# A change to a kernel

A Trainium2 kernel in raw Bass. Each change is traced through the code before it is run; then its result is given, and at the end why.

## The inputs

From the reference program:

~~~python
D_MODEL = 1024
BATCH = 1
SEQ = 1024
DEPTH = 1
CHUNK = 64
Q_BLOCK = 128
CONV_WIDTH = 512
CONV_GROUPS = 8
CONV_K = 3
MLA_HEADS = 4
QK_NOPE = 128
QK_ROPE = 64
QK_HEAD = QK_NOPE + QK_ROPE
V_HEAD = 128
Q_LORA = 384
KV_LORA = 256
MLA_WIDTH = MLA_HEADS * V_HEAD
ROPE_THETA = 10000.0
MIX_WIDTH = CONV_WIDTH + MLA_WIDTH
IN_PROJ = 3 * CONV_WIDTH + Q_LORA + KV_LORA + QK_ROPE
N_EXPERTS = 32
TOP_K = 4
D_FF = 1024
SWIGLU_LIMIT = 7.0
SWIGLU_ALPHA = 1.702
EPS = 1e-6
kernel_name = "hymba_conv_mla_moe_streaming_block"
_drawn_inputs = setup_inputs
def setup_inputs(seed: int = 0) -> dict:
    key = jax.random.key(seed)
    ks = jax.random.split(key, 18)
    def nrm(k, shape, scale):
        return jax.random.normal(k, shape, jnp.float32) * scale
    def gain(k, shape):
        return 1.0 + 0.02 * jax.random.normal(k, shape, jnp.float32)
    L = DEPTH
    return {
        "x": nrm(ks[0], (BATCH, SEQ, D_MODEL), 1.0),
        "norm_mix": gain(ks[1], (L, D_MODEL)),
        "w_in": nrm(ks[2], (L, D_MODEL, IN_PROJ), D_MODEL ** -0.5),
        "conv_w": nrm(ks[3], (L, CONV_K, CONV_WIDTH), CONV_K ** -0.5),
        "q_norm": gain(ks[4], (L, Q_LORA)),
        "w_uq": nrm(ks[5], (L, Q_LORA, MLA_HEADS * QK_HEAD), Q_LORA ** -0.5),
        "kv_norm": gain(ks[6], (L, KV_LORA)),
        "w_ukv": nrm(ks[7], (L, KV_LORA, MLA_HEADS * (QK_NOPE + V_HEAD)), KV_LORA ** -0.5),
        "q_head_norm": gain(ks[8], (L, QK_HEAD)),
        "k_head_norm": gain(ks[9], (L, QK_HEAD)),
        "w_o": nrm(ks[10], (L, MIX_WIDTH, D_MODEL), MIX_WIDTH ** -0.5),
        "norm_ffn": gain(ks[11], (L, D_MODEL)),
        "w_router": nrm(ks[12], (L, D_MODEL, N_EXPERTS), D_MODEL ** -0.5),
        "b_router": nrm(ks[13], (L, N_EXPERTS), 0.01),
        "w_gate_up": nrm(ks[14], (L, N_EXPERTS, D_MODEL, 2 * D_FF), D_MODEL ** -0.5),
        "b_gate_up": nrm(ks[15], (L, N_EXPERTS, 2 * D_FF), 0.02),
        "w_down": nrm(ks[16], (L, N_EXPERTS, D_FF, D_MODEL), D_FF ** -0.5),
        "b_down": nrm(ks[17], (L, N_EXPERTS, D_MODEL), 0.02),
    }
def setup_inputs(seed=0):
    import zlib
    import numpy as np
    out = dict(_drawn_inputs(seed))
    spreads = {}
    factors = {'q_norm': 5.887,
     'kv_norm': 4.949,
     'q_head_norm': 7.746,
     'k_head_norm': 8.0,
     'b_gate_up': 16.595,
     'b_down': 19.199,
     'norm_ffn': 4.252,
     'b_router': 5.422}
    for name, (base, spread) in spreads.items():
        noise = np.random.default_rng([zlib.crc32(name.encode()), seed]).standard_normal(out[name].shape)
        drawn = base * np.exp(spread * noise) if base else spread * noise
        out[name] = __import__('jax').numpy.asarray(drawn.astype(out[name].dtype))
    for name, factor in factors.items():
        out[name] = (out[name] * factor).astype(out[name].dtype)
    return out
~~~

## The kernel

This version passes the check below. Parts that the changes do not touch are left out, as marked.

~~~python
from contextlib import ExitStack, contextmanager
import numpy as np
import concourse.bass as bass
from concourse import mybir
ALU = mybir.AluOpType
ACT = mybir.ActivationFunctionType
AX_X = mybir.AxisListType.X
F32 = mybir.dt.float32
BF16 = mybir.dt.bfloat16
I32 = mybir.dt.int32
U32 = mybir.dt.uint32
P = 128
SEQ, D = 1024, 1024
NT = SEQ // P
KD = D // P
CONV, TAPS = 512, 3
NF = CONV // P
HEADS, NOPE, ROPE, VH = 4, 128, 64, 128
HALF = ROPE // 2
QKH = NOPE + ROPE
QL, KVL = 384, 256
LOW = QL + KVL + ROPE
IN_PROJ = 3 * CONV + LOW
QW, KVW = HEADS * QKH, HEADS * (NOPE + VH)
NCQ, NCKV = QL // P, KVL // P
E, TOPK, FF = 32, 4, 1024
LIMIT, ALPHA = 7.0, 1.702
EPS = 1e-6
THETA = 10000.0
CHUNK = 64
SCALE = 1.0 / QKH ** 0.5
NEG = -3.0e38
SLOTS = 160
G = SLOTS // 32
Q = P // 32
QD = D // Q
MAX_TILES = E + (SEQ * TOPK - E) // SLOTS
LEVELS = -(-SEQ // SLOTS)
GROUP = 6
GROUPS = -(-(MAX_TILES + 1) // GROUP)
TABLE = 68
WIDTHS = [P, 132, 136, 141, 146, 152, SLOTS]
PIECES = 12
PIECE = 2048
NC = FF // P
ROUTE = 6
def constants():
    tok = np.arange(SEQ, dtype=np.float32).reshape(NT, P)
    inv = (np.float32(THETA) ** (-np.arange(HALF, dtype=np.float32) / np.float32(HALF))).astype(np.float32)
    ang = (tok[:, :, None] * inv[None, None, :]).astype(np.float32)
    cos = np.cos(ang).astype(np.float32).transpose(1, 0, 2).reshape(P, NT * HALF)
    sin = np.sin(ang).astype(np.float32).transpose(1, 0, 2).reshape(P, NT * HALF)
    p = np.arange(P, dtype=np.float32)[:, None]
    lane = p % 32 + 32 * np.arange(G, dtype=np.float32)[None, :]
    parts = {
        "ident": np.eye(P, dtype=np.float32),
        "before": (p < np.arange(P, dtype=np.float32)[None, :]).astype(np.float32),
        "ones": np.ones((P, P), np.float32),
        "slot": np.tile(np.arange(SLOTS, dtype=np.float32), (P, 1)),
        "cos": cos, "sin": sin, "nsin": -sin,
        "expert": np.tile(np.arange(E, dtype=np.float32), (P, 1)),
        "pad": -Q * (SEQ + lane),
        "padq": Q * (SEQ + lane) + p // 32,
        "tokp": p,
        "tokq": Q * p,
        "tilebase": np.tile(np.arange(NT, dtype=np.float32) * P * Q, (P, 1)),
        "eps": np.full((P, 1), EPS, np.float32),
    }
    at, where = 0, {}
    for name, a in parts.items():
        where[name] = (at, a.shape[1])
        at += a.shape[1]
    return np.ascontiguousarray(np.concatenate(list(parts.values()), 1).astype(np.float32)), where
def attention_steps():
    steps = []
    units = NT * HEADS
    for n in range(units + 2):
# ... lines 78 to 80 left out
        if n >= 2:
            steps.append(("PV", n - 2))
        if h == 0 and i > 1:
            steps.append(("WO", 2 * (i - 2) + 1))
        if h == 2 and i > 1:
            steps.append(("HT", i - 2))
        if h == 2 and i:
            steps.append(("OT", i - 1))
        if h == 3 and i > 1:
            steps.append(("RT", i - 2))
        if h == 3 and i:
            steps.append(("WO", 2 * (i - 1)))
        if 0 < n <= units:
# ... lines 94 to 96 left out
def tiles(eng, body):
    body(0, True, False)
    with eng.Fori(1, NT - 1) as i:
        body(i, False, False)
    body(NT - 1, False, True)
@contextmanager
def expert_tiles(eng, used):
    with eng.Fori(0, GROUPS * GROUP, GROUP) as first:
        with eng.If(first < used):
            with eng.Fori(first, first + GROUP) as t:
                yield t
class Chain:
    def __init__(self, eng, sem, wait=None):
        self.wait, self.sem, self.base, self.n = wait or eng.wait_ge, sem, 0, 0
    def at(self, base):
        self.base, self.n = base, 0
    def link(self, ins):
        self.n += 1
        ins.then_inc(self.sem, 1)
        self.wait(self.sem, self.base + self.n)
def mid(ap, n):
    return ap.rearrange("p (o n) -> p o n", o=1).to_broadcast([ap.shape[0], n, ap.shape[1]])
def last(ap, n):
    return ap.rearrange("p (n o) -> p n o", o=1).to_broadcast([ap.shape[0], ap.shape[1], n])
def build(nc, I, out):
    consts_np, where = constants()
    NCONST = consts_np.shape[1]
    consts_dram = nc.inline_tensor(consts_np, name="shape_constants").ap()
    ctx = ExitStack()
    with ctx:
        def sb(name, shape, dt=F32):
            return ctx.enter_context(nc.sbuf_tensor(name, shape, dt))
        def sem(name):
            return ctx.enter_context(nc.semaphore(name))
        consts = sb("consts", [P, NCONST])
        K = {n: consts[:, a:a + w] for n, (a, w) in where.items()}
# ... lines 133 to 144 left out
        psum = ctx.enter_context(nc.psum_tensor("psum", [P, 8 * 512], F32))
        bank = [psum[:, b * 512:(b + 1) * 512] for b in range(8)]
        AREA = 51190
        area = sb("area", [P, AREA])
        def view(off, *dims):
            n = int(np.prod(dims))
            assert off + n <= AREA, (off, n)
            v = area[:, off:off + n]
            if len(dims) == 2:
                return v.rearrange("p (a b) -> p a b", a=dims[0])
            if len(dims) == 3:
                return v.rearrange("p (a b c) -> p a b c", a=dims[0], b=dims[1])
            return v
        o = 0
        def take(*dims):
            nonlocal o
            v = view(o, *dims)
            o += int(np.prod(dims))
            return v
# ... lines 164 to 167 left out
        WIDE_END = o
# ... lines 169 to 178 left out
        SMALL_END = o
        convT = take(NF, SEQ)
        KEEP = o
# ... lines 182 to 184 left out
        ALL_END = o
        o = 0
        w_o = take(KD, D)
        prob = [take(SEQ) for _ in range(2)]
        probT = [take(NT, P) for _ in range(2)]
        o_sb, attnT = take(HEADS * VH), take(HEADS, P)
        h_sb = [take(D) for _ in range(2)]
        hf, hfT = take(D), take(KD, P)
        gf_row = take(D)
        w_r = take(KD, E)
        mask, gate = take(NT, E), take(NT, E)
        RING_LOW = o
        LOW_SLOTS = (WIDE_END - RING_LOW) // PIECE
        slot_at = [RING_LOW + s * PIECE for s in range(LOW_SLOTS)]
        slot_at += [SMALL_END + s * PIECE for s in range(PIECES - LOW_SLOTS)]
        assert slot_at[-1] + PIECE <= ALL_END
        slots = [view(a, PIECE) for a in slot_at]
        w_gu = [slots[s].rearrange("p (k n) -> p k n", k=KD) for s in range(8)]
        w_dn = [slots[8 + s].rearrange("p (k n) -> p k n", k=2) for s in range(4)]
        o = WIDE_END
        bguT, bdT = take(2 * NC, E), take(KD, E)
        bias_rows = take(2 * FF + D)
        lg, top8, idx8, idxf, em, br_row = take(E), take(8), take(8), take(8), take(E), take(E)
        idx8 = idx8.bitcast(U32)
        assert o <= SMALL_END
        o = 0
        xg = take(G, QD)
        xT, actT, outT = take(KD, SLOTS), take(NC, SLOTS), take(KD, SLOTS)
        rows = take(G, QD)
        g_c, u_c, sg, gs_t = take(2, SLOTS), take(2, SLOTS), take(2, SLOTS), take(SLOTS)
        u2_t = take(SLOTS)
        sel = take(NT, G * P // 2).rearrange("p t n -> p (t n)").bitcast(BF16).rearrange("p (t n) -> p t n", t=NT)
        slot = take(G * P // 2).bitcast(BF16)
        route = take(NT * E * ROUTE // 2).bitcast(BF16).rearrange("p (t e c) -> p t e c", t=NT, e=E)
        rank = take(NT, E)
        off = take(NT + 1, E)
        rl = take(NT)
# ... lines 222 to 225 left out
        jt_f = take(TABLE)
        held_i = take(TABLE).bitcast(I32)
        te_i, n_i = take(TABLE).bitcast(I32), take(1).bitcast(I32)
        row_q = take(TABLE * G).bitcast(U32)
# ... lines 230 to 233 left out
        res_t, part = take(NT, E), take(NT, E)
        assert o <= RING_LOW - 2 * NT * E, o
        hf_quarters = nc.dram_tensor("normed_rows", ((SEQ + SLOTS) * Q, QD), F32, kind="Internal").ap()
        acc_quarters = nc.dram_tensor("sum_rows", ((SEQ + SLOTS) * Q, QD), F32, kind="Internal").ap()
# ... lines 238 to 269 left out
        w_exp_in = [sem(f"w_exp_in{s}") for s in range(PIECES)]
        early_in = sem("early_in")
        sel_ready, idx_done, idx_ready, gathered = sem("sel_ready"), sem("idx_done"), sem("idx_ready"), sem("gathered")
        xT_ready = sem("xT_ready")
        gu_done, gu_read, sig_ready, act_ready = sem("gu_done"), sem("gu_read"), sem("sig_ready"), sem("act_ready")
        down_done, outT_ready = sem("down_done"), sem("outT_ready")
# ... lines 276 to 279 left out
        for st in steps:
            kind, n = st
            if kind in ("TP", "OT", "HT"):
                use_a[st] = len(use_a) + 1
            if kind == "HT" or (kind == "TP" and n // HEADS >= 4):
                use_b[st] = len(use_b) + 1
        RT_H, halves = {}, 0
        for kind, n in steps:
# ... lines 288 to 291 left out
        def _(sp):
# ... lines 293 to 306 left out
            def load_x(i, first, last_tile):
                if last_tile:
                    return
                sp.wait_ge(hn_ready, i + 1)
                sp.dma_start(xt, x_rows[bass.ds(i + 1, 1)].rearrange("a p n -> (a p) n")).then_inc(x_in, 16)
            tiles(sp, load_x)
            sp.wait_ge(qk_turned, NT)
# ... lines 314 to 317 left out
            sp.wait_ge(y_ready, NT)
            sp.dma_start(bias_rows[0:E, 0:2 * FF], I["b_gate_up"][0]).then_inc(bias_in, 16)
            sp.dma_start(bias_rows[0:E, 2 * FF:], I["b_down"][0]).then_inc(bias_in, 16)
            sp.dma_start(br_row[0:1, :], I["b_router"]).then_inc(bias_in, 16)
            sp.dma_start(w_o, I["w_o"][0].rearrange("(k p) n -> p k n", p=P)).then_inc(w_o_in, 16)
            sp.dma_start(w_r, I["w_router"][0].rearrange("(k p) n -> p k n", p=P)).then_inc(w_r_in, 16)
            sp.dma_start(gf_row, I["norm_ffn"].to_broadcast([P, D])).then_inc(row_in, 16)
            for i in range(2):
                sp.dma_start(h_sb[i], x_rows[i]).then_inc(hx_in[i], 16)
            def weights(e, piece, signal):
                q = piece // 2
                if piece < 8:
                    col = q * 256 + (piece % 2) * FF
                    src = w_gu_v[bass.ds(e, 1), :, :, col:col + 256]
                    dst = w_gu[piece]
                else:
                    k = 2 * (piece - 8)
                    src = w_dn_v[bass.ds(e, 1), :, k:k + 2, :]
                    dst = w_dn[piece - 8]
                sp.dma_start(dst, src.rearrange("a p k n -> (a p) k n")).then_inc(signal, 16)
            for piece in range(LOW_SLOTS):
                weights(0, piece, early_in)
            for i in range(NT):
                b = i % 2
                sp.wait_ge(h_ready, 2 * (i + 1))
                h_chunks = h_sb[b].rearrange("p (d q n) -> p d q n", d=KD, q=Q)
                for q in range(Q):
                    sp.dma_start(acc_by_chunk[i * P:(i + 1) * P, :, q, :], h_chunks[:, :, q, :]).then_inc(h_out, 16)
                sp.wait_ge(hf_ready, i + 1)
                sp.dma_start(hf_dram[i * P:(i + 1) * P, :], hf).then_inc(hf_out, 16)
                if i + 2 < NT:
                    sp.wait_ge(h_out, 16 * Q * (i + 1))
                    sp.dma_start(h_sb[b], x_rows[i + 2]).then_inc(hx_in[b], 16)
            sp.wait_ge(tables_ready, 1)
            n_tiles = sp.value_load(n_i[0:1, 0:1], min_val=1, max_val=MAX_TILES)
            e0 = sp.value_load(te_i[0:1, 0:1], min_val=0, max_val=E - 1)
            sp.wait_ge(early_in, 16 * LOW_SLOTS)
            with sp.If(e0 < 1):
                for piece in range(LOW_SLOTS):
                    sp.sem_inc(w_exp_in[piece], 16)
            with sp.Else():
                for piece in range(LOW_SLOTS):
                    weights(e0, piece, w_exp_in[piece])
            sp.wait_ge(gathered, 16 * G)
            for piece in range(LOW_SLOTS, PIECES):
                weights(e0, piece, w_exp_in[piece])
            with sp.Fori(1, MAX_TILES) as t:
                with sp.If(t < n_tiles):
                    e = sp.value_load(te_i[0:1, bass.ds(t, 1)], min_val=0, max_val=E - 1)
                    for piece in range(PIECES):
                        if piece < 8 and piece % 2 == 0:
                            sp.wait_ge(gu_done, t * NC - NC + piece + 2)
                        if piece >= 8:
                            sp.wait_ge(down_done, t * 4 - 4 + piece - 7)
                        weights(e, piece, w_exp_in[piece])
            sp.wait_ge(rows_free, n_tiles + 2)
            out_chunks = out[0].rearrange("t (d q n) -> t d q n", d=KD, q=Q)
            for q in range(Q):
                sp.dma_start(out_chunks[:, :, q, :], acc_by_chunk[0:SEQ, :, q, :]).then_inc(final_out, 16)
            sp.wait_ge(final_out, 16 * Q)
        @block.gpsimd
        def _(pool):
            g = nc.gpsimd
            def wait(sem, value):
                pool.wait_ge(sem, value)
                pool.sem_inc(pool_passed, 1)
            POOL_LINKS = 7
            ch = Chain(pool, pool_chain, wait)
            g.memset(u[:, :, 0:TAPS - 1], 0.0).then_inc(zero_ready, 1)
            def rotate(x, heads, i, dst, tmp):
                x4 = x.rearrange("p h (s n) -> p h s n", s=2)
                t4 = tmp.rearrange("p (c h s n) -> p c h s n", c=2, h=heads, s=2)
                cs, sn, ns = (a[:, bass.ds(i, 1), :].to_broadcast([P, heads, HALF]) for a in (cosT, sinT, nsinT))
                d4 = dst.rearrange("p (h s n) -> p h s n", h=heads, s=2)
                g.tensor_tensor(t4[:, 0, :, 0, :], x4[:, :, 0, :], cs, ALU.mult)
                g.tensor_tensor(t4[:, 0, :, 1, :], x4[:, :, 1, :], cs, ALU.mult)
                g.tensor_tensor(t4[:, 1, :, 0, :], x4[:, :, 1, :], ns, ALU.mult)
                ch.link(g.tensor_tensor(t4[:, 1, :, 1, :], x4[:, :, 0, :], sn, ALU.mult))
                return g.tensor_tensor(dst, tmp[:, 0:heads * ROPE], tmp[:, heads * ROPE:2 * heads * ROPE], ALU.add)
            zeros = v_sb[:, 0:2, :].rearrange("p a n -> p (a n)")
            g.memset(zeros, 0.0).then_inc(zero_ready, 1)
            wait(zero_ready, 2)
            for dram in (hf_dram, acc_dram):
                pool.dma_start(dram[SEQ:SEQ + P, :], zeros).then_inc(zero_out, 16)
                pool.dma_start(dram[SEQ + P:, :], zeros[0:SLOTS - P, :]).then_inc(zero_out, 16)
            wait(consts_in, 16)
            wait(small_in, 16 * 7)
            def body(i, first, last_tile):
# ... lines 406 to 416 left out
                ch.link(g.tensor_tensor(conv_t, u[:, :, 1:P + 1], last(taps[:, 1, :], P), ALU.mult))
                ch.link(g.tensor_tensor(conv_y, conv_y, conv_t, ALU.add))
                ch.link(g.tensor_tensor(conv_t, u[:, :, 2:P + 2], last(taps[:, 2, :], P), ALU.mult))
                ch.link(g.tensor_copy(u[:, :, 0:TAPS - 1], u[:, :, P:P + TAPS - 1]))
                g.tensor_tensor(conv_y, conv_y, conv_t, ALU.add).then_inc(y_ready, 1)
                wait(q_normed, i * HEADS + HEADS)
                if not first:
# ... lines 424 to 428 left out
            pool.sem_inc(rows_free, 1)
            def gather(col):
                g.tensor_copy(pick, row_q[:, bass.ds(col * G, G)]).then_inc(pick_ready, 1)
                wait(pick_ready, col)
                for k in range(G):
                    g.indirect_dma_start(xg[:, k, :], None, hf_quarters, bass.IndirectOffsetOnAxis(
                        ap=pick[:, k:k + 1], axis=0)).then_inc(gathered, 16)
            def scatter(col):
                wait(rows_ready, col * G + G)
                g.tensor_copy(put, row_q[:, bass.ds(col * G, G)]).then_inc(put_ready, 1)
                wait(put_ready, col + 1)
                for k in range(G):
                    g.indirect_dma_start(acc_quarters, bass.IndirectOffsetOnAxis(ap=put[:, k:k + 1], axis=0),
                                         rows[:, k, :], None, compute_op=ALU.add).then_inc(scattered, 16)
                wait(scattered, col * 16 * G + 16 * G)
                pool.sem_inc(rows_free, 1)
            n_tiles = pool.value_load(n_i[0:1, 0:1], min_val=1, max_val=MAX_TILES)
            wait(h_out, 16 * Q * NT)
            wait(hf_out, 16 * NT)
            wait(idx_ready, 2)
            gather(1)
            g.memset(outT, 0.0).then_inc(zero_ready, 1)
            with expert_tiles(pool, n_tiles + 1) as t:
                with pool.If(t < n_tiles):
                    wait(idx_ready, t * 2 + 4)
                    wait(gathered, t * 16 * G + 16 * G)
                    wait(xT_ready, t + 1)
                    gather(t + 2)
                    scatter(t)
# ... lines 458 to 461 left out
        def _(act):
            A = nc.scalar.activation
# ... lines 464 to 469 left out
            def norm_x(j, first):
                act.wait_ge(x_in, j * 16 + 16)
                if not first:
                    act.wait_ge(hn_turned, j)
                A(hn, xt, ACT.Square, scale=1.0 / D ** 0.5, accum_out=ms_x).then_inc(x_sq, 1)
                act.wait_ge(x_sq, j + 1)
                A(std_x, ms_x, ACT.Sqrt, bias=eps).then_inc(x_std, 1)
                act.wait_ge(x_rstd, j + 1)
                A(hn, xt, ACT.Copy, scale=rstd_x).then_inc(hn_ready, 1)
            def q_turned(j):
                act.wait_ge(qk_turned, j + 1)
                A(qT_n[:, :, bass.ds(j * P, P)], bank[0].rearrange("p (h n) -> p h n", h=HEADS),
                  ACT.Copy).then_inc(qT_ready, 1)
                A(qT_r[:, :, bass.ds(j * P, P)], bank[7][:, 0:2 * P].rearrange("p (h n) -> p h n", h=2),
                  ACT.Copy).then_inc(qT_ready, 1)
                A(kT_r[:, :, bass.ds(j * P, P)], bank[7][:, 2 * P:].rearrange("p (h n) -> p h n", h=2),
                  ACT.Copy).then_inc(qT_ready, 1)
            def body(i, first, last_tile):
# ... lines 488 to 518 left out
                for c in range(2):
                    src = kv[c].rearrange("p (h s n) -> p h s n", h=2, s=2)[:, :, 1, :]
                    dst = v_sb[:, bass.ds(i, 1), c * 256:(c + 1) * 256].rearrange("p a (h n) -> p (a h) n", h=2)
                    A(dst, src, ACT.Copy).then_inc(v_ready, 1)
                act.wait_ge(head_sum, i + 1)
                A(hsd, hs, ACT.Sqrt, scale=1.0 / QKH, bias=eps).then_inc(head_std, 1)
# ... lines 525 to 531 left out
            for kind, n in steps:
                if kind == "S":
                    i = n // HEADS
                    L = (i + 1) * P
                    act.wait_ge(s_max, n + 1)
                    if n >= 2:
                        act.wait_ge(turn_a, use_a[("TP", n - 2)])
                        if ("TP", n - 2) in use_b:
                            act.wait_ge(turn_b, use_b[("TP", n - 2)])
                    sc = psum[:, (n % 2) * 1024:(n % 2) * 1024 + L]
                    A(prob[n % 2][:, 0:L], sc, ACT.Exp, scale=SCALE, bias=mx[:, n:n + 1],
                      accum_out=sm[:, n:n + 1]).then_inc(exp_done, 1)
                if kind == "TP":
                    i = n // HEADS
                    act.wait_ge(turn_a, use_a[(kind, n)])
                    if n >= 2:
                        act.wait_ge(pv_done, n - 1)
                    m = min(i + 1, 4)
                    A(probT[n % 2][:, 0:m, :], bank[4][:, 0:m * P].rearrange("p (k n) -> p k n", k=m),
                      ACT.Copy).then_inc(turn_a_read, 1)
# ... lines 552 to 556 left out
                if kind == "HT":
# ... lines 558 to 560 left out
                    A(hfT[:, 0:4, :], bank[4].rearrange("p (k n) -> p k n", k=4), ACT.Copy).then_inc(turn_a_read, 1)
                if kind == "WO" and n % 2:
                    i = n // 2
                    act.wait_ge(h_ready, n + 1)
# ... lines 565 to 575 left out
            act.wait_ge(zero_ready, 3)
            act.sem_inc(outT_ready, 8)
            n_tiles = act.value_load(n_i[0:1, 0:1], min_val=1, max_val=MAX_TILES)
            def sigmoid(t, c):
                act.wait_ge(gu_read, t * 16 + 2 * c + 5)
                A(sg[:, c % 2, :], g_c[:, c % 2, :], ACT.Sigmoid, scale=ALPHA).then_inc(sig_ready, 1)
            def flush_rows(col):
                for k in range(G):
                    act.wait_ge(rows_turned, col * G + k + 1)
                    A(rows[:, k, :], rows[:, k, :], ACT.Copy,
                      scale=gate_q[:, bass.ds(col * G + k, 1)]).then_inc(rows_ready, 1)
            with expert_tiles(act, n_tiles + 1) as t:
                with act.If(t < n_tiles):
                    e = act.value_load(te_i[0:1, bass.ds(t, 1)], min_val=0, max_val=E - 1)
                    for c in range(NC):
                        sigmoid(t, c)
                        if c == 2:
                            flush_rows(t)
                    act.wait_ge(down_done, t * 4 + 4)
                    for d in range(KD):
                        A(outT[:, d, :], bank[2 + d // 3][:, (d % 3) * SLOTS:(d % 3 + 1) * SLOTS], ACT.Identity,
                          bias=bdT[:, d, bass.ds(e, 1)]).then_inc(outT_ready, 1)
                with act.Else():
                    with act.If(t < n_tiles + 1):
                        flush_rows(t)
        @block.tensor
        def _(pe):
            mm, tr = nc.tensor.matmul, nc.tensor.transpose
            pe.wait_ge(consts_in, 16)
            def turn_hn(j):
                pe.wait_ge(hn_ready, j + 1)
                for k in range(KD):
                    ins = tr(bank[k // 4][:, (k % 4) * P:(k % 4 + 1) * P], hn[:, k * P:(k + 1) * P], ident)
                ins.then_inc(hn_turned, 1)
            def turn_qk(j):
# ... lines 611 to 621 left out
                ins.then_inc(qk_turned, 1)
            def channels(bk, col):
                for f in range(NF):
                    for k in range(KD):
                        ins = mm(bk[:, f * P:(f + 1) * P], w_in[:, k, col + f * P:col + (f + 1) * P], hnT[:, k, :],
                                 start=(k == 0), stop=(k == KD - 1))
                return ins
            def body(i, first, last_tile):
                pe.wait_ge(hnT_ready, i * 2 + 2)
                if first:
                    pe.wait_ge(w_low_in, 16)
                else:
                    pe.wait_ge(u_ready, i)
                    channels(bank[2], CONV)
# ... lines 636 to 643 left out
                if first:
                    pe.wait_ge(w_cx_in, 16)
                    channels(bank[2], CONV)
                else:
                    turn_qk(i - 1)
                    pe.wait_ge(k_normed, i * HEADS)
# ... lines 650 to 694 left out
            for kind, n in steps:
# ... lines 696 to 741 left out
                if kind == "WO":
# ... lines 743 to 751 left out
                    for k in range(2 * NF):
                        lhs = convT[:, k, i * P:(i + 1) * P] if k < NF else attnT[:, k - NF, :]
                        ins = mm(bank[7], lhs, w_o[:, k, c * 512:(c + 1) * 512], start=(k == 0), stop=(k == 2 * NF - 1))
                    ins.then_inc(wo_done, 1)
# ... lines 756 to 772 left out
            mm(bank[2][0:1, 256:256 + P], tab[:, 2:3], ident, start=True, stop=True).then_inc(tab_turned, 1)
            def index(t):
                pe.wait_ge(sel_ready, t + 1)
                e = pe.value_load(te_i[0:1, bass.ds(t, 1)], min_val=0, max_val=E - 1)
                for j in range(G):
                    for k in range(NT):
                        rhs = route[:, k, bass.ds(e, 1), :].rearrange("p a c -> p (a c)")
                        ins = mm(bank[7][:, 8 * j:8 * j + ROUTE], sel[:, k, P * j:P * j + P], rhs,
                                 start=(k == 0), stop=(k == NT - 1))
                ins.then_inc(idx_done, 1)
            def gate_up(t, c, width):
                q, cc = c // 2, (c % 2) * P
                bk = bank[c % 2]
                pe.wait_ge(gu_read, t * 16 + 2 * c + 2)
                if c % 2 == 0:
                    pe.wait_ge(w_exp_in[2 * q], t * 16 + 16)
                for k in range(KD):
                    mm(bk[:, 0:width], w_gu[2 * q][:, k, cc:cc + P], xT[:, k, 0:width], start=(k == 0), stop=(k == KD - 1))
                if c % 2 == 0:
                    pe.wait_ge(w_exp_in[2 * q + 1], t * 16 + 16)
                for k in range(KD):
                    ins = mm(bk[:, SLOTS:SLOTS + width], w_gu[2 * q + 1][:, k, cc:cc + P], xT[:, k, 0:width],
                             start=(k == 0), stop=(k == KD - 1))
                ins.then_inc(gu_done, 1)
            def down(t, q, width):
                pe.wait_ge(w_exp_in[8 + q], t * 16 + 16)
                pe.wait_ge(act_ready, t * 8 + 2 * q + 2)
                if q == 0:
                    pe.wait_ge(outT_ready, t * 8 + 8)
                for kk in range(2):
                    for d in range(KD):
                        ins = mm(bank[2 + d // 3][:, (d % 3) * SLOTS:(d % 3) * SLOTS + width],
                                 w_dn[q][:, kk, d * P:(d + 1) * P], actT[:, 2 * q + kk, 0:width],
                                 start=(q == 0 and kk == 0 and d % 3 == 0), stop=(q == 3 and kk == 1),
                                 skip_group_check=True)
                ins.then_inc(down_done, 1)
            pe.wait_ge(route_ready, 1)
            n_tiles = pe.value_load(n_i[0:1, 0:1], min_val=1, max_val=MAX_TILES)
            index(0)
            def expert_tile(t, width):
                pe.wait_ge(xT_ready, t + 1)
                gate_up(t, 0, width)
                gate_up(t, 1, width)
                pe.wait_ge(idx_ready, t * 2 + 2)
                index(t + 1)
                for c in range(2, NC):
                    gate_up(t, c, width)
                for q in range(4):
                    down(t, q, width)
            with expert_tiles(pe, n_tiles) as t:
                tokens = pe.value_load(held_i[0:1, bass.ds(t, 1)])
                def narrowest(widths):
                    if len(widths) > 1:
                        half = len(widths) // 2
                        with pe.If(tokens < widths[half - 1] + 1):
                            narrowest(widths[:half])
                        with pe.Else():
                            narrowest(widths[half:])
                    elif widths[0]:
                        expert_tile(t, widths[0])
                    else:
                        pe.nop()
                narrowest([0] + WIDTHS)
        @block.vector
        def _(dve):
            V = nc.vector
            ch = Chain(dve, dve_chain)
            dve.wait_ge(consts_in, 16)
            dve.wait_ge(g_mix_in, 16)
            ms_x, std_x, rstd_x = stat[:, 0:1], stat[:, 1:2], stat[:, 2:3]
            c_sd, c_rs, kp_ss = stat[:, 5:7], stat[:, 7:9], stat[:, 9:10]
            hs, hsd, hrs = stat[:, 10:18], stat[:, 18:26], stat[:, 26:34]
            def rstd(j):
                dve.wait_ge(x_std, j + 1)
                V.reciprocal(rstd_x, std_x).then_inc(x_rstd, 1)
            def hnT_out(j, first):
                dve.wait_ge(hn_turned, j + 1)
                if not first:
                    dve.wait_ge(b_done, j)
                for c in range(2):
                    V.tensor_tensor(hnT[:, 4 * c:4 * c + 4, :], bank[c].rearrange("p (k n) -> p k n", k=4),
                                    last(g_mix[:, 4 * c:4 * c + 4], P), ALU.mult).then_inc(hnT_ready, 1)
            def kT_out(j):
                dve.wait_ge(qk_turned, j + 1)
                V.tensor_copy(kT_n[:, :, bass.ds(j * P, P)],
                              bank[1].rearrange("p (h n) -> p h n", h=HEADS)).then_inc(kT_ready, 1)
            def body(i, first, last_tile):
# ... lines 860 to 891 left out
                dve.wait_ge(head_sq, i * 8 + 8)
                V.tensor_scalar(hs[:, HEADS:], hs[:, HEADS:], kp_ss, None, ALU.add).then_inc(head_sum, 1)
                dve.wait_ge(head_std, i + 1)
                V.reciprocal(hrs, hsd).then_inc(head_rstd, 1)
# ... lines 896 to 919 left out
            for kind, n in steps:
                if kind == "S":
                    i = n // HEADS
                    L = (i + 1) * P
# ... lines 924 to 949 left out
                if kind == "WO":
# ... lines 951 to 953 left out
                    V.tensor_tensor(h_sb[i % 2][:, c * 512:(c + 1) * 512], h_sb[i % 2][:, c * 512:(c + 1) * 512],
                                    bank[7], ALU.add).then_inc(h_ready, 1)
                    if c:
                        if i == 0:
# ... lines 958 to 1016 left out
            V.tensor_copy(jt_f, bank[2][:, 0:TABLE])
            V.tensor_copy(held_i[0:1, :], bank[2][0:1, 256:256 + TABLE])
            ch.link(V.tensor_copy(te_i[0:1, :], bank[2][0:1, 128:128 + TABLE]))
            V.engine_nop().then_inc(tables_ready, 1)
# ... lines 1021 to 1034 left out
            dve.wait_ge(route_ready, 1)
            n_tiles = dve.value_load(n_i[0:1, 0:1], min_val=1, max_val=MAX_TILES)
            D_LINKS = 1 + 4 + NC
            start = ch.base + ch.n
            dve.sem_inc(gu_read, 4)
            def select(t):
                e = dve.value_load(te_i[0:1, bass.ds(t, 1)], min_val=0, max_val=E - 1)
                r = rank[:, :, bass.ds(e, 1)].rearrange("p t a -> p (t a)")
                ch.link(V.tensor_scalar(rl, r, jt_f[:, bass.ds(t, 1)], None, ALU.subtract))
                for k in range(NT):
                    ins = V.tensor_scalar(sel[:, k, :], slot, rl[:, k:k + 1], None, ALU.is_equal)
                ins.then_inc(sel_ready, 1)
            def index_out(t):
                dve.wait_ge(idx_done, t + 1)
                ch.link(V.tensor_copy(ix, bank[7][:, 0:8 * G].rearrange("p (g c) -> p g c", g=G)))
                ch.link(V.tensor_tensor(ix_pad, ix[:, :, 2], K["pad"], ALU.mult))
                V.tensor_tensor(ix_row, ix[:, :, 0], ix[:, :, 1], ALU.add)
                ch.link(V.tensor_tensor(ix_pad, ix_pad, K["padq"], ALU.add))
                ch.link(V.tensor_reduce(gate_q[:, bass.ds(t * G + G, G)], ix[:, :, 3:6], AX_X, ALU.add))
                V.tensor_tensor(row_q[:, bass.ds(t * G + G, G)], ix_row, ix_pad, ALU.add).then_inc(idx_ready, 2)
            def xT_out(t):
                dve.wait_ge(gathered, t * 16 * G + 16 * G)
                for k in range(G):
                    ins = V.transpose(xT[:, :, 32 * k:32 * k + 32], xg[:, k, :].rearrange("p (r c) -> p c r", c=KD))
                ins.then_inc(xT_ready, 1)
            def rows_out(col):
                dve.wait_ge(outT_ready, col * 8 + 8)
                dve.wait_ge(rows_free, col + 1)
                for k in range(G):
                    V.transpose(rows[:, k, :].rearrange("p (d n) -> p d n", d=KD),
                                outT[:, :, 32 * k:32 * k + 32]).then_inc(rows_turned, 1)
            def clamp(t, e, c):
                bk, b = bank[c % 2], c % 2
                dve.wait_ge(gu_done, t * NC + c + 1)
                V.tensor_scalar(g_c[:, b, :], bk[:, 0:SLOTS], bguT[:, c, bass.ds(e, 1)], LIMIT,
                                ALU.add, ALU.min).then_inc(gu_read, 1)
                V.tensor_scalar(u_c[:, b, :], bk[:, SLOTS:2 * SLOTS], bguT[:, NC + c, bass.ds(e, 1)], -LIMIT,
                                ALU.add, ALU.max).then_inc(gu_read, 1)
            def product(t, c):
                b = c % 2
                dve.wait_ge(gu_read, t * 16 + 2 * c + 6)
                V.tensor_scalar(u2_t, u_c[:, b, :], LIMIT, 1.0, ALU.min, ALU.add)
                dve.wait_ge(sig_ready, t * NC + c + 1)
                ch.link(V.tensor_tensor(gs_t, g_c[:, b, :], sg[:, b, :], ALU.mult))
                ins = V.tensor_tensor(actT[:, c, :], u2_t, gs_t, ALU.mult)
                ins.then_inc(act_ready, 1)
                dve.wait_ge(act_ready, t * NC + c + 1)
            ch.at(start)
            select(0)
            index_out(0)
            xT_out(0)
            start = ch.base + ch.n
            with expert_tiles(dve, n_tiles + 1) as t:
                with dve.If(t < n_tiles):
                    ch.at(t * D_LINKS + start)
                    e = dve.value_load(te_i[0:1, bass.ds(t, 1)], min_val=0, max_val=E - 1)
                    select(t + 1)
                    clamp(t, e, 0)
                    clamp(t, e, 1)
                    product(t, 0)
                    rows_out(t)
                    index_out(t + 1)
                    for c in range(2, NC):
                        clamp(t, e, c)
                        product(t, c - 1)
                    product(t, NC - 1)
                    xT_out(t + 1)
                    assert ch.n == D_LINKS
                with dve.Else():
                    with dve.If(t < n_tiles + 1):
                        rows_out(t)
_INS = ["x", "norm_mix", "w_in", "conv_w", "q_norm", "w_uq", "kv_norm", "w_ukv", "q_head_norm", "k_head_norm",
        "w_o", "norm_ffn", "w_router", "b_router", "w_gate_up", "b_gate_up", "w_down", "b_down"]
def kernel(**inputs):
    import numpy as _np
    import concourse.bacc as _bacc
    from concourse.bass_utils import run_bass_kernel_spmd as _run
    nc = _bacc.Bacc("TRN2", target_bir_lowering=False, num_devices=1)
    arrays, args = {}, {}
    for name in _INS:
        a = _np.ascontiguousarray(inputs[name])
        arrays[f"in_{name}"] = a
        args[name] = nc.dram_tensor(f"in_{name}", a.shape, mybir.dt.from_np(a.dtype), kind="ExternalInput").ap()
    out = nc.dram_tensor("out_0", (1, SEQ, D), F32, kind="ExternalOutput").ap()
# ... lines 1119 to 1122 left out
~~~

## The check

Each version is built for the chip and then run in the instruction-level simulator with its race detector on. The run must end, and the outputs must be finite and agree with the reference within bounds. A version can fail by a data race, a semaphore race, a deadlock, NaN or inf, wrong values, a read of memory that it has not written, or a refusal by the build. The simulator fills memory that was never written with NaN and refuses most reads of bytes that still belong to an earlier tile. The race detector takes semaphore waits and drains, with what follows from them, as order. Queue order serves between TensorE's matmuls and transposes, except in the row-tile case below; on another engine it does not order a compute instruction's write after an earlier compute instruction's read, whatever the distance. It also counts as data races, when nothing orders them, two engines on one PSUM bank and 32-partition quadrant, reads included; two matmuls from different row tiles of one tiling mode into one bank and quadrant; and two Pool instructions in which different Q7 cores both read or both write the same 16 partitions, the cores being counted from each operand's start partition. A wait on an engine's compute instruction covers its earlier compute instructions. Most reads of SBUF or PSUM bytes last written under another tensor's name are refused, padding included.

## Change 1, to the kernel above

~~~diff
--- before.py
+++ after.py
@@ -39,10 +39,12 @@
 GROUP = 6
 GROUPS = -(-(MAX_TILES + 1) // GROUP)
 TABLE = 68
-WIDTHS = [P, 132, 136, 141, 146, 152, SLOTS]
-PIECES = 12
+WIDTHS = [P, P + 16, SLOTS]
+PIECES = 6
 PIECE = 2048
 NC = FF // P
+HALVES = 2
+NH = NC // HALVES
 ROUTE = 6
 def constants():
     tok = np.arange(SEQ, dtype=np.float32).reshape(NT, P)
@@ -199,8 +201,8 @@
         slot_at += [SMALL_END + s * PIECE for s in range(PIECES - LOW_SLOTS)]
         assert slot_at[-1] + PIECE <= ALL_END
         slots = [view(a, PIECE) for a in slot_at]
-        w_gu = [slots[s].rearrange("p (k n) -> p k n", k=KD) for s in range(8)]
-        w_dn = [slots[8 + s].rearrange("p (k n) -> p k n", k=2) for s in range(4)]
+        w_gu = [slots[s].rearrange("p (k n) -> p k n", k=KD) for s in range(4)]
+        w_dn = [slots[4 + s].rearrange("p (k n) -> p k n", k=2) for s in range(2)]
         o = WIDE_END
         bguT, bdT = take(2 * NC, E), take(KD, E)
         bias_rows = take(2 * FF + D)
@@ -209,7 +211,7 @@
         assert o <= SMALL_END
         o = 0
         xg = take(G, QD)
-        xT, actT, outT = take(KD, SLOTS), take(NC, SLOTS), take(KD, SLOTS)
+        xT, actT, outT = take(KD, SLOTS), take(NH, SLOTS), take(KD, SLOTS)
         rows = take(G, QD)
         g_c, u_c, sg, gs_t = take(2, SLOTS), take(2, SLOTS), take(2, SLOTS), take(SLOTS)
         u2_t = take(SLOTS)
@@ -324,19 +326,25 @@
             sp.dma_start(gf_row, I["norm_ffn"].to_broadcast([P, D])).then_inc(row_in, 16)
             for i in range(2):
                 sp.dma_start(h_sb[i], x_rows[i]).then_inc(hx_in[i], 16)
-            def weights(e, piece, signal):
-                q = piece // 2
-                if piece < 8:
-                    col = q * 256 + (piece % 2) * FF
+            def weights(e, h, piece, signal):
+                if piece < 4:
+                    col = h * (FF // 2) + (piece // 2) * 256 + (piece % 2) * FF
                     src = w_gu_v[bass.ds(e, 1), :, :, col:col + 256]
                     dst = w_gu[piece]
                 else:
-                    k = 2 * (piece - 8)
+                    k = h * NH + 2 * (piece - 4)
                     src = w_dn_v[bass.ds(e, 1), :, k:k + 2, :]
-                    dst = w_dn[piece - 8]
+                    dst = w_dn[piece - 4]
                 sp.dma_start(dst, src.rearrange("a p k n -> (a p) k n")).then_inc(signal, 16)
+            def refill(e, t, h):
+                for piece in range(PIECES):
+                    if piece in (0, 2):
+                        sp.wait_ge(gu_done, t * NC + (h - 1) * NH + piece + 2)
+                    if piece >= 4:
+                        sp.wait_ge(down_done, t * 4 + (h - 1) * 2 + piece - 3)
+                    weights(e, h, piece, w_exp_in[piece])
             for piece in range(LOW_SLOTS):
-                weights(0, piece, early_in)
+                weights(0, 0, piece, early_in)
             for i in range(NT):
                 b = i % 2
                 sp.wait_ge(h_ready, 2 * (i + 1))
@@ -357,19 +365,16 @@
                     sp.sem_inc(w_exp_in[piece], 16)
             with sp.Else():
                 for piece in range(LOW_SLOTS):
-                    weights(e0, piece, w_exp_in[piece])
+                    weights(e0, 0, piece, w_exp_in[piece])
             sp.wait_ge(gathered, 16 * G)
             for piece in range(LOW_SLOTS, PIECES):
-                weights(e0, piece, w_exp_in[piece])
+                weights(e0, 0, piece, w_exp_in[piece])
+            refill(e0, 0, 1)
             with sp.Fori(1, MAX_TILES) as t:
                 with sp.If(t < n_tiles):
                     e = sp.value_load(te_i[0:1, bass.ds(t, 1)], min_val=0, max_val=E - 1)
-                    for piece in range(PIECES):
-                        if piece < 8 and piece % 2 == 0:
-                            sp.wait_ge(gu_done, t * NC - NC + piece + 2)
-                        if piece >= 8:
-                            sp.wait_ge(down_done, t * 4 - 4 + piece - 7)
-                        weights(e, piece, w_exp_in[piece])
+                    for h in range(HALVES):
+                        refill(e, t, h)
             sp.wait_ge(rows_free, n_tiles + 2)
             out_chunks = out[0].rearrange("t (d q n) -> t d q n", d=KD, q=Q)
             for q in range(Q):
@@ -587,14 +592,16 @@
             with expert_tiles(act, n_tiles + 1) as t:
                 with act.If(t < n_tiles):
                     e = act.value_load(te_i[0:1, bass.ds(t, 1)], min_val=0, max_val=E - 1)
-                    for c in range(NC):
+                    for c in range(NH):
                         sigmoid(t, c)
                         if c == 2:
                             flush_rows(t)
-                    act.wait_ge(down_done, t * 4 + 4)
+                    act.wait_ge(down_done, t * 4 + 2)
                     for d in range(KD):
                         A(outT[:, d, :], bank[2 + d // 3][:, (d % 3) * SLOTS:(d % 3 + 1) * SLOTS], ACT.Identity,
                           bias=bdT[:, d, bass.ds(e, 1)]).then_inc(outT_ready, 1)
+                    for c in range(NH, NC):
+                        sigmoid(t, c)
                 with act.Else():
                     with act.If(t < n_tiles + 1):
                         flush_rows(t)
@@ -780,47 +787,46 @@
                         ins = mm(bank[7][:, 8 * j:8 * j + ROUTE], sel[:, k, P * j:P * j + P], rhs,
                                  start=(k == 0), stop=(k == NT - 1))
                 ins.then_inc(idx_done, 1)
-            def gate_up(t, c, width):
+            def gate_up(m, c, width):
                 q, cc = c // 2, (c % 2) * P
                 bk = bank[c % 2]
-                pe.wait_ge(gu_read, t * 16 + 2 * c + 2)
+                pe.wait_ge(gu_read, m * 8 + 2 * c + 2)
                 if c % 2 == 0:
-                    pe.wait_ge(w_exp_in[2 * q], t * 16 + 16)
+                    pe.wait_ge(w_exp_in[2 * q], m * 16 + 16)
                 for k in range(KD):
                     mm(bk[:, 0:width], w_gu[2 * q][:, k, cc:cc + P], xT[:, k, 0:width], start=(k == 0), stop=(k == KD - 1))
                 if c % 2 == 0:
-                    pe.wait_ge(w_exp_in[2 * q + 1], t * 16 + 16)
+                    pe.wait_ge(w_exp_in[2 * q + 1], m * 16 + 16)
                 for k in range(KD):
                     ins = mm(bk[:, SLOTS:SLOTS + width], w_gu[2 * q + 1][:, k, cc:cc + P], xT[:, k, 0:width],
                              start=(k == 0), stop=(k == KD - 1))
                 ins.then_inc(gu_done, 1)
-            def down(t, q, width):
-                pe.wait_ge(w_exp_in[8 + q], t * 16 + 16)
-                pe.wait_ge(act_ready, t * 8 + 2 * q + 2)
+            def down(m, q, width):
+                pe.wait_ge(w_exp_in[4 + q], m * 16 + 16)
                 if q == 0:
-                    pe.wait_ge(outT_ready, t * 8 + 8)
+                    pe.wait_ge(outT_ready, m * 8 + 8)
                 for kk in range(2):
+                    pe.wait_ge(act_ready, m * NH + 2 * q + kk + 1)
                     for d in range(KD):
                         ins = mm(bank[2 + d // 3][:, (d % 3) * SLOTS:(d % 3) * SLOTS + width],
                                  w_dn[q][:, kk, d * P:(d + 1) * P], actT[:, 2 * q + kk, 0:width],
-                                 start=(q == 0 and kk == 0 and d % 3 == 0), stop=(q == 3 and kk == 1),
+                                 start=(q == 0 and kk == 0 and d % 3 == 0), stop=(q == 1 and kk == 1),
                                  skip_group_check=True)
                 ins.then_inc(down_done, 1)
             pe.wait_ge(route_ready, 1)
             n_tiles = pe.value_load(n_i[0:1, 0:1], min_val=1, max_val=MAX_TILES)
             index(0)
             def expert_tile(t, width):
-                pe.wait_ge(xT_ready, t + 1)
-                gate_up(t, 0, width)
-                gate_up(t, 1, width)
+                with pe.Fori(t * HALVES, t * HALVES + HALVES) as m:
+                    for c in range(NH):
+                        gate_up(m, c, width)
+                    for q in range(2):
+                        down(m, q, width)
+            with expert_tiles(pe, n_tiles) as t:
+                tokens = pe.value_load(held_i[0:1, bass.ds(t, 1)])
                 pe.wait_ge(idx_ready, t * 2 + 2)
                 index(t + 1)
-                for c in range(2, NC):
-                    gate_up(t, c, width)
-                for q in range(4):
-                    down(t, q, width)
-            with expert_tiles(pe, n_tiles) as t:
-                tokens = pe.value_load(held_i[0:1, bass.ds(t, 1)])
+                pe.wait_ge(xT_ready, t + 1)
                 def narrowest(widths):
                     if len(widths) > 1:
                         half = len(widths) // 2
@@ -828,11 +834,9 @@
                             narrowest(widths[:half])
                         with pe.Else():
                             narrowest(widths[half:])
-                    elif widths[0]:
+                    else:
                         expert_tile(t, widths[0])
-                    else:
-                        pe.nop()
-                narrowest([0] + WIDTHS)
+                narrowest(WIDTHS)
         @block.vector
         def _(dve):
             V = nc.vector
@@ -1058,7 +1062,7 @@
                     ins = V.transpose(xT[:, :, 32 * k:32 * k + 32], xg[:, k, :].rearrange("p (r c) -> p c r", c=KD))
                 ins.then_inc(xT_ready, 1)
             def rows_out(col):
-                dve.wait_ge(outT_ready, col * 8 + 8)
+                dve.wait_ge(outT_ready, col * 16 + 8)
                 dve.wait_ge(rows_free, col + 1)
                 for k in range(G):
                     V.transpose(rows[:, k, :].rearrange("p (d n) -> p d n", d=KD),
@@ -1076,29 +1080,37 @@
                 V.tensor_scalar(u2_t, u_c[:, b, :], LIMIT, 1.0, ALU.min, ALU.add)
                 dve.wait_ge(sig_ready, t * NC + c + 1)
                 ch.link(V.tensor_tensor(gs_t, g_c[:, b, :], sg[:, b, :], ALU.mult))
-                ins = V.tensor_tensor(actT[:, c, :], u2_t, gs_t, ALU.mult)
+                ins = V.tensor_tensor(actT[:, c % NH, :], u2_t, gs_t, ALU.mult)
                 ins.then_inc(act_ready, 1)
                 dve.wait_ge(act_ready, t * NC + c + 1)
+            def sum_halves(t):
+                dve.wait_ge(down_done, t * 4 + 4)
+                dve.wait_ge(outT_ready, t * 16 + 16)
+                for d in range(KD):
+                    V.tensor_tensor(outT[:, d, :], outT[:, d, :], bank[2 + d // 3][:, (d % 3) * SLOTS:(d % 3 + 1) * SLOTS],
+                                    ALU.add).then_inc(outT_ready, 1)
             ch.at(start)
             select(0)
             index_out(0)
             xT_out(0)
+            select(1)
             start = ch.base + ch.n
             with expert_tiles(dve, n_tiles + 1) as t:
                 with dve.If(t < n_tiles):
                     ch.at(t * D_LINKS + start)
                     e = dve.value_load(te_i[0:1, bass.ds(t, 1)], min_val=0, max_val=E - 1)
-                    select(t + 1)
                     clamp(t, e, 0)
                     clamp(t, e, 1)
                     product(t, 0)
                     rows_out(t)
                     index_out(t + 1)
+                    select(t + 2)
                     for c in range(2, NC):
                         clamp(t, e, c)
                         product(t, c - 1)
                     product(t, NC - 1)
                     xT_out(t + 1)
+                    sum_halves(t)
                     assert ch.n == D_LINKS
                 with dve.Else():
                     with dve.If(t < n_tiles + 1):
~~~

### Trace

1. Hunks in order.
 - Constants: `WIDTHS = [P, P + 16, SLOTS]`, `PIECES = 6`, `HALVES = 2`, `NH = 4`.
 - Ring: `w_gu` has 4 slots, `w_dn` has 2. `actT` shrinks from 8 to 4 chunks.
 - SP: `weights(e, h, ...)` and a new `refill`, waiting on `gu_done` and `down_done`; a prologue `refill(e0, 0, 1)`.
 - Activation: evacuates banks 2-4 after `down_done` 4t+2, between sigmoids 3 and 4.
 - PE: `gate_up` and `down` are indexed by the half m = 2t+h; `index(t + 1)` moves to the tile's head; the `act_ready` wait moves inside `kk`; the zero width goes.
 - Vector: `rows_out` waits col*16+8; `product` writes `actT[:, c % NH, :]`; `sum_halves` is new; `select` runs two tiles ahead.

2. Slot space. `slot_at` takes LOW_SLOTS entries plus `range(PIECES - LOW_SLOTS)`. The parts before `RING_LOW` sum to 8192 + 2048 + 2048 + 1024 + 2048 + 2048 + 1024 + 256 + 512 = 19200. The takes that give `WIDE_END` its value are in omitted lines, so LOW_SLOTS cannot be formed. Whether it exceeds 6, which would break `w_dn[piece - 4]`, stays unsettled. The `actT` take only shrinks.

3. Weight addresses. For h=1, piece=3: col = 512 + 256 + 1024 = 1792, and 1792+256 = 2048, the end of the row. For h=1, piece=5: k = 4+2 = 6, so chunks 6 and 7. All eight FF chunks are covered once over the two halves.

4. Does a refill overwrite a piece in use? At t=0, h=1, piece 0 waits `gu_done` 0+0+0+2 = 2, after chunks 0 and 1 of half 0. Piece 2 waits 4. Piece 4 waits `down_done` 0+0+5-3... that is 2 with piece 5; for piece 4 it is 1. At t=1, h=0, piece 0 waits 8-4+2 = 6, half 1's chunk 1. Each `w_exp_in` semaphore gains 16 per half, and PE waits m*16+16. The next DMA on it starts only after PE consumed the former, so no two are in flight on one semaphore.

5. `gu_read` arithmetic. It starts at 4 and gains 2 per clamp. For global chunk n = 4m+c, bank c%2 is free once clamp n-2 is done, at 4+2(n-1) = 2n+2 = 8m+2c+2. That is the new wait. Parity holds because 4m is even.

6. `outT_ready` arithmetic. It starts at 8. Activation adds 8 (16t+16), `sum_halves` adds 8 (16t+24). `down(2t)` waits 16t+8, `down(2t+1)` waits 16t+16, so banks 2-4 are evacuated before the second half's start flags clear them. `rows_out(t+1)` waits 16t+24. `sum_halves` waits `down_done` 4t+4 and 16t+16, so its PSUM reads meet neither PE nor Activation on a bank. Each instruction has one PSUM input and an fp32 SBUF output, legal on VectorE. Does Activation overwrite `outT` before the old rows leave? `flush_rows(t)` waits `rows_turned` t*G+k+1, up to t*G+5, ahead of the `outT` write.

7. `select` and `index`. The prologue gives `sel_ready` 1 and 2; PE's `index(1)` at t=0 needs 2. `select(1)` overwrites `sel` after `index_out(0)` waited `idx_done` 1. In the loop `select(t + 2)` follows `index_out(t + 1)`, whose `idx_done` t+2 closes the read. MAX_TILES is 32 + 4064//160 = 57, so the largest table index of `select(t + 2)` is 58, below 68. Links per trip: 4 + 1 + 8 = 13 = `D_LINKS`, so the assert holds.

8. `actT` now has four chunks. Product 4 writes chunk 0, which `down(2t, 0)` reads. Is that ordered? `clamp(t, e, 4)` waits `gu_done` 8t+5, and PE increments that only after the downs of half 2t. The overwrite is therefore ordered, but the same dependency needs a look in the other direction.

9. Run tile 0 on PE, m=0. `gate_up(0, 0..3)` brings `gu_done` to 4. Then `down(0, 0)` waits `act_ready` 1 and 2, and `down(0, 1)` waits m*NH + 2*q + kk + 1 = 3 at kk=0 and 4 at kk=1. Only after it does the `Fori` reach m=1 and `gate_up(1, 0)`, whose last matmul makes `gu_done` 5.

10. Run tile 0 on Vector: clamp 0, clamp 1, product 0 (`act_ready` 1), `rows_out(0)`, `index_out(1)`, `select(2)`. Then `for c in range(2, NC)` performs `clamp(t, e, c)` before `product(t, c - 1)`:
 - c=2: clamp needs `gu_done` 3; product 1 gives `act_ready` 2.
 - c=3: clamp needs 4; product 2 gives 3.
 - c=4: clamp waits `gu_done >= 0*8 + 4 + 1 = 5`; product 3, which would give `act_ready` 4, is behind it.

11. Can anything release either side? `act_ready` is incremented only in `product`, on Vector, and product 3 stands after the blocked wait. `gu_done` is incremented only in `gate_up` on PE, and chunk 4 stands behind `down(0, 1)` kk=1, blocked at `act_ready` 4 with value 3. PE needs product 3; Vector needs chunk 4. The wait is on the issuing queue, and TensorE matmuls stay in program order, so no reordering lets `gate_up(1, 0)` by. The cycle does not depend on width or timing and occurs in the first tile. In the former code all eight `gate_up` calls preceded the downs, so clamp 4 had no such dependency.

12. Do earlier phases or other engines stop sooner? `index(1)` on PE at t=0 waits `idx_ready` 2, given by `index_out(0)`. `gate_up(0, 2)` waits `gu_read` 6, given by clamp 0; `gate_up(0, 3)` waits 8, given by clamp 1. Activation's sigmoid 2 needs `gu_read` 9, given within clamp 2; its `flush_rows(0)` needs `rows_turned`, given by `rows_out(0)`, whose `rows_free` 1 comes from Pool's initial increment. Activation then stops at `down_done` 2, behind PE. The path reaches the cycle.

13. Forecast: the half-width schedule is consistent in banks, slots and counts as far as printed, but Vector keeps its one-chunk lag across the half boundary. A certain hang in tile 0 outranks the unsettled slot count.

Verdict before the run: it deadlocks (chance of passing: 3 in 100).

### Result

The version deadlocked.

~~~text
DeadlockException: Deadlock detected!
simulate(): machine quiescent with 37 timeline(s) still parked — deadlock:
  Core 0: DVE waits for PE, PE waits for DVE.
  The program has branches, so an instruction said to be still to come may never run.
  Core 0: DVE is stuck at I-5301 (FusedRegOps, just before kernel.py:1073): gu_done (Sem196) is 4 and must be >= 5. PE I-3297 (Matmult, kernel.py:801) adds 1 on each pass of its loop, and PE is stuck in that loop at I-3398; 11 more instructions would add to it.
  Core 0: PE is stuck at I-
~~~

## Trying a fix

Steps 9 to 11 found it: DVE's `gu_done` wait for 5 at 4 is clamp 4, ahead of product 3. The printed PE entry is cut. Product 3 must come first. Separately, `expert_tiles` also yields PE indices beyond `n_tiles`, whose zero-width escape was removed; guard them as well.

~~~diff
--- before.py
+++ after.py
@@ -825,7 +825,4 @@
             with expert_tiles(pe, n_tiles) as t:
                 tokens = pe.value_load(held_i[0:1, bass.ds(t, 1)])
-                pe.wait_ge(idx_ready, t * 2 + 2)
-                index(t + 1)
-                pe.wait_ge(xT_ready, t + 1)
                 def narrowest(widths):
                     if len(widths) > 1:
@@ -837,5 +834,9 @@
                     else:
                         expert_tile(t, widths[0])
-                narrowest(WIDTHS)
+                with pe.If(t < n_tiles):
+                    pe.wait_ge(idx_ready, t * 2 + 2)
+                    index(t + 1)
+                    pe.wait_ge(xT_ready, t + 1)
+                    narrowest(WIDTHS)
         @block.vector
         def _(dve):
@@ -1107,6 +1108,9 @@
                     select(t + 2)
                     for c in range(2, NC):
+                        if c == NH:
+                            product(t, c - 1)
                         clamp(t, e, c)
-                        product(t, c - 1)
+                        if c != NH:
+                            product(t, c - 1)
                     product(t, NC - 1)
                     xT_out(t + 1)
~~~

Product 3 needs only `gu_read` 12 and `sig_ready` 4 in tile 0, both available before chunk 4, so `down(0, 1)` finishes and clamp 4 follows. Links stay at 13. The guard stops PE from waiting for weights that SP never loads after the last tile. The remaining risks are the omitted table entry read by `select(n_tiles + 1)`, the nested branch on PE, and a race that the early hang hid. The printed counts favour a pass. Chance of passing: 82 in 100.

The patched version produced NaN or inf.

~~~text
NonfiniteError: area has 2048 nonfinite elements, 6.25%
~~~

### A second try, on top of the first

The hang is gone; a fault it hid now shows: 2048 of 32768 elements of `area`, the size of one `rows_out` transpose. `down` writes only `width` columns, yet Activation and `sum_halves` read all `SLOTS`. At width 128, chunk d=5 leaves bank 3 columns 448 to 479 stale. The last scores, L=1024 at offset 1024, put keys 960 to 991 there. A mask by `CHUNK` likely holds `NEG` on 64 query rows: 64*32 = 2048. One copy of -3.0e38 is finite; the added `sum_halves` adds it to itself, giving -inf. One cure is that each half defines every column. The first pass of `down` can run over `SLOTS`, because `product` fills all of `actT`; a bank memset would need ordering against left-out Activation reads.

~~~diff
--- before.py
+++ after.py
@@ -808,7 +808,8 @@
                 for kk in range(2):
                     pe.wait_ge(act_ready, m * NH + 2 * q + kk + 1)
+                    cols = SLOTS if q == 0 and kk == 0 else width
                     for d in range(KD):
-                        ins = mm(bank[2 + d // 3][:, (d % 3) * SLOTS:(d % 3) * SLOTS + width],
-                                 w_dn[q][:, kk, d * P:(d + 1) * P], actT[:, 2 * q + kk, 0:width],
+                        ins = mm(bank[2 + d // 3][:, (d % 3) * SLOTS:(d % 3) * SLOTS + cols],
+                                 w_dn[q][:, kk, d * P:(d + 1) * P], actT[:, 2 * q + kk, 0:cols],
                                  start=(q == 0 and kk == 0 and d % 3 == 0), stop=(q == 1 and kk == 1),
                                  skip_group_check=True)
~~~

Every half now overwrites all 160 columns of each chunk before they are read, so no attention score reaches `sum_halves`. Columns beyond `width` get finite values: the gate is capped at 7, its sigmoid removes large negatives, and `u` is clamped. Three chunks still end at column 480, and the `act_ready` wait already covers the whole `actT` chunk. What remains is a further hidden fault in the later tiles or at the tail, whose counts check out. Chance of passing: 87 in 100.

The patched version passed the check.

The run confirms the three edits of the two tries together, though not on a chip. It cures both observed faults. The `n_tiles` guard was not proven alone: it matters only when the last group of six holds unused indices. The `NEG` mask reading guessed at left-out lines. The sentence that no attention score reaches `sum_halves` holds only for what banks 2 to 4 kept: `gate_up` still writes only `width` columns of banks 0 and 1, so whatever those banks kept beyond them still passes through `clamp` and `product` into `actT` and the first pass of `down`, limited by the clamps and the sigmoid. Given up are Vector's one-chunk lead at the half boundary and `width` on each half's first pass. Zeroing banks 2 to 4 before the loop is another place to mend.

## Why change 1 failed

Waits across two in-order queues must form no cycle: the product that completes a half's `actT` has to precede any wait for the next half's first chunk. Before the change all eight `gate_up` calls preceded the first `down`.

The second rule is that values in columns that no matmul wrote must stay finite through every step that reads them, even where the rows made from them carry a gate of zero: zero times inf is NaN. The Trainium skill's page "PSUM — Partial Sum Buffer" says that a first matmul clears bits, not data, so unwritten columns keep what was there. Before the change Activation only copied such columns once, with a bias.

Third, `expert_tiles` tests `first < used` once per group, so its body must tolerate indices beyond the used tiles. The zero width supplied that.

A chip would hang too in the version before the fixes: the waits cannot be satisfied in either instruction stream, the kind of hang the Trainium skill's page "Debugging Trainium Hangs" lists first. Not run on a chip.

The trace in hindsight. Steps 9 to 11 decided the hang. Step 1 noted that the zero width goes, and step 6 checked who touches banks 2 to 4, but neither asked what the unused tile indices or the columns beyond `width` would meet. "The half-width schedule is consistent in banks, slots and counts" in step 13 was therefore too wide. The doubt of step 2 is settled by the build: a LOW_SLOTS above 6 would index `w_dn[piece - 4]` past its two entries while building, yet the simulator ran.

To carry over. When a loop on one engine is split so that a consumer phase runs between producer chunks, check every software-pipelined partner at the split: a lagging step that the consumer phase needs must be issued before the partner waits for the first chunk of the next part. When a copy becomes a sum, check also what the columns that no matmul wrote contain, and when an escape for empty work is removed, check every index the loop still yields.
